# A change to a kernel

A Trainium2 kernel in raw Bass. Each change is traced through the code before it is run; then its result is given, and at the end why.

## The inputs

From the reference program:

~~~python
D_MODEL = 1024
BATCH = 1
SEQ = 256
DEPTH = 2
N_MIXERS = 2
N_MLSTM = (DEPTH + 1) // 2
N_HGRN = DEPTH // 2
CHUNK = 64
M_HEADS = 8
M_DV = D_MODEL // M_HEADS
M_DQK = M_DV // 2
M_QK = M_HEADS * M_DQK
M_V = M_HEADS * M_DV
M_PROJ = 2 * M_QK + 2 * M_V + 2 * M_HEADS
CONV_K = 4
IGATE_CAP = 15.0
HG_EXPAND = 128
HG_HEADS = D_MODEL // HG_EXPAND
HG_DK = HG_EXPAND
HG_DV = D_MODEL // HG_HEADS
HG_PROJ = 2 * HG_HEADS * HG_DK + 2 * D_MODEL
D_FF = 2816
N_EXPERTS = 8
TOP_K = 2
D_FF_EXPERT = D_FF // 2
EPS = 1e-6
NEG = -1e30
F_FLOOR = 1e-30
DEPTH_2 = 1
MEM_LEN = 256
MOBA_HEADS = 8
MOBA_HEAD_DIM = 64
MOBA_BLOCK = 256
MOBA_TOPK = 3
FOX_HEADS = 8
FOX_HEAD_DIM = 64
MEM_HEADS = 4
MEM_HEAD_DIM = 128
Q_BLOCK = 128
ROPE_THETA = 500000.0
ROPE_FRACTION_DIV = 4
N_BRANCHES = 3
D_FF_2 = ((-((-8 * D_MODEL) // 3)) + 255) // 256 * 256
NORM_EPS = 1e-6
MOBA_WIDTH = MOBA_HEADS * MOBA_HEAD_DIM
FOX_WIDTH = FOX_HEADS * FOX_HEAD_DIM
MEM_WIDTH = MEM_HEADS * MEM_HEAD_DIM
def setup_inputs(seed=0):
    out = dict(first_inputs(seed))
    for name, value in second_inputs(seed + 1).items():
        if name != "x":
            out[name + "_2"] = value
    return out
def setup_inputs(seed=0):
    import zlib
    import numpy as np
    out = dict(_drawn_inputs(seed))
    spreads = {}
    factors = {'norm1_w': 3.685,
     'norm2_w': 2.859,
     'm_i_bias': 8.0,
     'm_conv_b': 8.0,
     'm_norm_w': 6.537,
     'h_norm_w': 4.588,
     'g_q_moba_2': 4.199,
     'g_k_moba_2': 5.651,
     'g_q_fox_2': 4.697,
     'g_k_fox_2': 4.615,
     'g_q_mem_2': 8.0,
     'g_k_mem_2': 8.0,
     'g_mem_2': 5.847,
     'b_forget_2': 32.272}
    for name, (base, spread) in spreads.items():
        noise = np.random.default_rng([zlib.crc32(name.encode()), seed]).standard_normal(out[name].shape)
        drawn = base * np.exp(spread * noise) if base else spread * noise
        out[name] = jnp.asarray(drawn.astype(out[name].dtype))
    for name, factor in factors.items():
        out[name] = (out[name] * factor).astype(out[name].dtype)
    return out
~~~

## The kernel

This version passes the check below. Parts that the changes do not touch are left out, as marked.

~~~python
from contextlib import ExitStack
import numpy as np
import concourse.bass as bass
from concourse import mybir
SEQ, D = 256, 1024
KT = D // 128
TT = SEQ // 128
M_HEADS, M_DQK, M_DV = 8, 64, 128
M_QK, M_V = M_HEADS * M_DQK, M_HEADS * M_DV
H_HEADS, H_D = 8, 128
D_FF, N_EXPERTS = 2816, 8
D_GROUP = D_FF // 2
# ... lines 13 to 24 left out
C_ID, C_CAUSAL, C_CAUSALT, C_COS, C_SIN, C_FOX, C_RANK, C_LEVEL = 0, 128, 256, 384, 400, 416, 434, 448
# ... lines 26 to 67 left out
M_BEFORE = "wwaawwwwwwawawaa"
# ... lines 69 to 121 left out
def build(nc, t, out):
# ... lines 123 to 125 left out
    with ctx:
        ctx.enter_context(nc.allow_non_contiguous_dma(reason="small parameters"))
        def sb(name, shape, dt=fp):
            return ctx.enter_context(nc.sbuf_tensor(name, shape, dt))
        def sem(name):
            return ctx.enter_context(nc.semaphore(name))
# ... lines 132 to 134 left out
        X = sb("X", [128, TT, D])
        AH = sb("AH", [128, KT, SEQ], fr)
        AL = sb("AL", [128, KT, SEQ], fr)
# ... lines 138 to 147 left out
        mod = sb("mod", [128, 4, KT])
# ... lines 149 to 153 left out
        with ExitStack() as plain:
            AF = plain.enter_context(nc.sbuf_tensor("AF", [128, KT, SEQ], fp))
            TS = plain.enter_context(nc.sbuf_tensor("TS", [128, TT, D], fp))
# ... lines 157 to 163 left out
        ss, rs = col[:, 0:16], col[:, 16:32]
# ... lines 165 to 176 left out
        scl = col[:, 224:232]
# ... lines 178 to 186 left out
        ada_used = sem("ada_used")
        ada_sum, gate_in, late_gate = sem("ada_sum"), sem("gate_in"), sem("late_gate")
        ps_free = sem("ps_free")
# ... lines 190 to 194 left out
        cleared, ones_set, consts_set = sem("cleared"), sem("ones_set"), sem("consts_set")
        rows_t, vec_set, cond_set = sem("rows_t"), sem("vec_set"), sem("cond_set")
        x_ready, x_part, tile_used, f_high = sem("x_ready"), sem("x_part"), sem("tile_used"), sem("f_high")
        sq_done = sem("sq_done")
        ts_ready, tp_done, a_ready = sem("ts_ready"), sem("tp_done"), sem("a_ready")
# ... lines 200 to 215 left out
        e_gather, e_high, e_in = sem("e_gather"), sem("e_high"), sem("e_in")
# ... lines 217 to 219 left out
        fcum_set, qk_ready, qk_set = sem("fcum_set"), sem("qk_ready"), sem("qk_set")
        fox_set = sem("fox_set")
# ... lines 222 to 227 stand in the diff
            return ap.rearrange("p (i n) -> p i n", i=TT)
        qk = Z[:, 0:2048].rearrange("p (k t) -> p k t", k=KT)
# ... lines 230 to 239 left out
        flatT = TS[:, :, :].rearrange("p i n -> p (i n)")
# ... lines 241 to 320 left out
        def _(sp):
# ... lines 322 to 333 left out
            def m_unit(w, wm, k0, nk, c0, n=512):
                slot = load(w, wm[:, k0:k0 + nk, c0:c0 + n], nk * n, lambda r: r.rearrange("p (k n) -> p k n", k=nk))
                u, _ = w.next_unit()
                w.free_at[slot] = (w_lo, u + 1)
# ... lines 338 to 346 left out
            def m_matrix(w, wm, c0, chunks, kts=KT):
                for c in range(chunks):
                    for k0 in range(0, kts, 4):
                        m_unit(w, wm, k0, 4, c0 + 512 * c)
# ... lines 351 to 428 left out
            sp.dma_start(out_rows[:, :, 0:512], X[:, :, 0:512]).then_inc(out_done, 16)
            for i in range(TT):
                sp.wait_ge(out_ready, i + 2)
                sp.dma_start(out_rows[:, i, 512:D], X[:, i, 512:D]).then_inc(out_done, 16)
            sp.wait_ge(out_done, 48)
        @block.gpsimd
        def _(pool):
            pool.memset(ones[:, :], 1.0).then_inc(ones_set, 1)
# ... lines 437 to 441 left out
        def _(act):
# ... lines 443 to 450 left out
            act.dma_start(X[:, :, :], t["x"][0].rearrange("(i p) n -> p i n", p=128)).then_inc(x_in, 16)
# ... lines 452 to 475 left out
            def root(n, c0=0):
                roots[0] += 1
                act.wait_ge(root_in, roots[0])
                act.activation(rs[:, c0:c0 + n], rs[:, c0:c0 + n], ACT.Sqrt).then_inc(root_out, 1)
            halves_set = [0]
            def second_half(scale, shift=None, split=True):
# ... lines 482 to 485 left out
                for k in range(4):
# ... lines 487 to 489 left out
                    else:
                        ins = act.activation(AF[:, 4 + k, :], src, ACT.Identity, bias=shift[:, 4 + k:5 + k],
                                             scale=scale[:, 4 + k:5 + k])
# ... lines 493 to 496 left out
            def features_high(scale, qs=(0, 1)):
                n = halves_set[0]
                halves_set[0] += qs[-1]
                for q in qs:
                    act.wait_ge(tp_done, FEATURE_TPS[n] - 1 + q)
                    bank = 2 * ((FEATURE_PAIRS[n] - 1 + q) % 4)
                    for k in range(4):
                        kk = 4 * q + k
                        act.activation(AH[:, kk, :], ps[:, bank + k // 2, SEQ * (k % 2):SEQ * (k % 2) + SEQ], ACT.Identity,
                                       scale=scale if isinstance(scale, float) else scale[:, kk:kk + 1]).then_inc(f_high, 1)
# ... lines 507 to 535 left out
            def memory_load():
                act.dma_start(TS[:, :, :], t["mem_2"][0].rearrange("(i p) n -> p i n", p=128)).then_inc(mem_in, 16)
# ... lines 538 to 544 left out
            def memory_high(bank, q):
                for k in range(4):
                    kk = 4 * q + k
                    ins = act.activation(AH[:, kk, :], ps[:, bank + k // 2, SEQ * (k % 2):SEQ * (k % 2) + SEQ], ACT.Identity,
                                         scale=vec[:, V_GMEM + kk:V_GMEM + kk + 1])
# ... lines 550 to 559 left out
            def expert(v, e, tiles, last=False):
# ... lines 561 to 567 left out
                def output(c):
                    act.wait_ge(w_used, first + 12 + 3 * (c + 1))
                    bank = banks[12 + 2 * c]
                    act.activation(e_out_h[:, 0:tiles, 512 * c:512 * c + 512], ps[:, bank:bank + tiles, :],
                                   ACT.Copy).then_inc(e_set, 1)
# ... lines 573 to 579 left out
                for j in range(LEAD, 18 + LEAD):
# ... lines 581 to 597 left out
                    if j == 17:
                        output(0)
                    if j == 18:
                        output(1)
            def two_experts(v, e, last=False):
# ... lines 603 to 608 left out
                def output(x, c):
                    act.wait_ge(w_used, first + 18 * x + 12 + 3 * (c + 1))
                    act.activation(e_out_h[:, x, 512 * c:512 * c + 512], ps[:, banks[E_DOWN[x][c]], :], ACT.Copy)\
                       .then_inc(e_set, 1)
# ... lines 613 to 622 left out
                    act.activation(AH[:, 4 * q:4 * q + 4, :], features_of(banks[E_GATHER[q]], 4, TT), ACT.Copy)\
                       .then_inc(e_high, 1)
                if last:
# ... lines 626 to 631 stand in the diff
                        if j == 3 and x == 0:
                            act.wait_ge(place_tp, e + 1)
                            act.activation(place[:, :, :].rearrange("p j t -> p (j t)"), ps[:, banks[0], :], ACT.Copy)\
# ... lines 635 to 643 left out
                                next_input(0)
                            hidden_high(x, 2)
                        if j == 17:
# ... lines 647 to 653 stand in the diff
            w = Walk()
            act.wait_ge(x_in, 16)
            act.wait_ge(cleared, 2)
            for i in range(TT):
                act.activation(AF[:, 4 * i:4 * i + 4, :].rearrange("p k t -> p (k t)"), X[:, i, :], ACT.Square,
                               accum_out=ss[:, i:i + 1]).then_inc(sq_done, 1)
            act.dma_start(bias8[0:8, 0:1], t["m_i_bias"].rearrange("o h -> h o")).then_inc(small_in, 16)
            act.dma_start(bias8[32:40, 1:2], t["m_f_bias"].rearrange("o h -> h o")).then_inc(small_in, 16)
# ... lines 662 to 667 stand in the diff
                    if kind == "a":
                        skip_raw(w, 1)
                    else:
                        hi(w)
            take(M_BEFORE[0:1])
            act.dma_start(cst[:, C_ID + 128:], t["shape_consts"][:, C_ID + 128:]).then_inc(cst_in, 16)
            act.wait_ge(mod_set, 1)
            second_half(scl, mod[:, 0, :])
# ... lines 676 to 678 left out
            take(M_BEFORE[1:5])
            act.wait_ge(g_vec, 1)
            act.activation(rows[:, 0, :], rows[:, 0, :], ACT.Tanh, bias=bias8[0:8, 2:3], scale=1.0 / 15.0)
            link(act.activation(rows[:, 3, :], rows[:, 2, :], ACT.Exp, scale=-1.0))
            act.activation(rows[:, 3, :], rows[:, 3, :], ACT.Ln, bias=1.0).then_inc(g_act, 1)
            take(M_BEFORE[5:7])
            act.wait_ge(g_vec, 2)
            act.activation(rows[:, 7, :], rows[:, 7, :], ACT.Exp, scale=-1.0).then_inc(g_act, 1)
            take(M_BEFORE[7:9])
            for q in range(2):
                act.wait_ge(conv_done, q + 1)
                act.activation(qk[:, 4 * q:4 * q + 4, :], qk[:, 4 * q:4 * q + 4, :], ACT.Silu).then_inc(qk_silu, 1)
                take(M_BEFORE[9 + 2 * q:11 + 2 * q])
            def values_out(c):
# ... lines 693 to 699 left out
                act.sem_inc(ps_free, 1)
# ... lines 701 to 703 left out
            def output_gate(c):
                act.wait_ge(w_used, 10 + 2 * c)
                act.activation(og[:, :, 512 * c:512 * c + 512], ps[:, 6:8, :], ACT.Tanh, scale=0.5).then_inc(ogs_set, 1)
                act.wait_ge(ogs_set, c + 1)
                act.sem_inc(ps_free, 1)
# ... lines 709 to 718 left out
            for slot in range(M_HEADS + 1):
                if slot in (3, 7):
                    output_gate(slot // 4)
                if slot < M_HEADS:
# ... lines 723 to 727 left out
                    act.activation(em[:, h % 2, 256:384], ps[:, bank, 256:384], ACT.Exp, bias=gcol[:, 1, h:h + 1],
                                   scale=-1.0).then_inc(m_exp, 1)
# ... lines 730 to 791 left out
            def forget_out(c):
# ... lines 793 to 797 left out
                act.activation(hk[:, cut].rearrange("p (b n) -> p b n", b=2), src, ACT.Sigmoid, scale=-1.0).then_inc(u_free, 1)
                act.wait_ge(u_free, 2 * c + 1)
                act.wait_ge(h_vec, 2)
                for k in range(4 * c, 4 * c + 4):
                    one = slice(SEQ * k, SEQ * k + SEQ)
                    ins = act.activation(flatA[:, one], flatA[:, one], ACT.Identity, bias=lbc[:, k:k + 1],
                                         scale=lbc[:, 8 + k:9 + k])
# ... lines 805 to 842 left out
            def normed_high(c):
# ... lines 844 to 846 left out
                for k in range(4):
                    kk = 4 * c + k
                    act.activation(HH[:, kk, :], ps[:, bank + k // 2, SEQ * (k % 2):SEQ * (k % 2) + SEQ], ACT.Identity,
                                   scale=vec[:, V_HNORM + kk:V_HNORM + kk + 1]).then_inc(n_high, 1)
# ... lines 851 to 923 left out
            def memory_out(c):
# ... lines 925 to 927 left out
                act.sem_inc(ps_free, 1)
# ... lines 929 to 949 left out
            def block_out(j):
# ... lines 951 to 953 left out
                act.sem_inc(ps_free, 1)
            def transposed_out(n):
# ... lines 956 to 961 left out
                act.sem_inc(ps_free, 1)
# ... lines 963 to 967 left out
            def fox_rows():
                act.wait_ge(fcum_set, 1)
                for h in range(A_HEADS):
                    ins = act.activation(fox_l[:, h, :], fcum, ACT.Identity, bias=cst[:, C_FOX + 10 + h:C_FOX + 11 + h],
                                         scale=cst[:, C_FOX + 2 + h:C_FOX + 3 + h])
# ... lines 973 to 1001 left out
            def gate(u):
# ... lines 1003 to 1007 left out
                act.sem_inc(ps_free, 1)
# ... lines 1009 to 1028 left out
        def _(pe):
            w = Walk()
            stage = [0]
            def pair(w):
                p, bank = w.next_pair()
                at_least(pe, ps_free, p - 3)
                return bank
# ... lines 1036 to 1058 left out
            def m_unit(w, bank, k0, nk, kts, sh=AH, sl=AL, s0=0, n=512, tiles=TT, t0=0, between=lambda: None,
                       by_tile=False):
                u, h = w.next_unit()
                if sh is AH:
                    input_half(k0 // 4)
                pe.wait_ge(w_lo, u + 1)
                wh = whi[:, h, 0:nk * n].rearrange("p (k n) -> p k n", k=nk)
                wl = wlo[:, h, 0:nk * n].rearrange("p (k n) -> p k n", k=nk)
                for i in range(tiles):
                    for k in range(nk):
                        kk = k0 + k
                        cut = slice(128 * (t0 + i), 128 * (t0 + i + 1))
                        ins = three(ps[:, bank + i, 0:n], sh[:, s0 + kk, cut], sl[:, s0 + kk, cut], wh[:, k, :], wl[:, k, :],
                                    kk == 0, kk == kts - 1)
                    if i == 0:
                        between()
                        if by_tile:
                            ins.then_inc(tile_used, 1)
                ins.then_inc(w_used, 1)
            def m_matrix(w, chunks, by_tile=False):
                for c in range(chunks):
                    bank = pair(w)
                    for k0 in (0, 4):
                        m_unit(w, bank, k0, 4, KT, by_tile=by_tile and c == chunks - 1 and k0 == 4)
            def keep_busy(w, n, bank=None):
                if bank is None:
                    at_least(pe, ps_free, w.pair - 3)
                    bank = 2 * w.pb
                for _ in range(n):
                    pe.matmul(ps[:, bank, 0:SEQ], ident, ones[:, :], start=True, stop=True)
            def transposes(w, before=0):
                stage[0] += 1
                keep_busy(w, before)
                for q in range(2):
                    pe.wait_ge(ts_ready, 2 * stage[0] - 1 + q)
                    bank = pair(w)
                    for k in range(4):
                        for i in range(TT):
                            ins = pe.transpose(ps[:, bank + k // 2, SEQ * (k % 2) + 128 * i:SEQ * (k % 2) + 128 * (i + 1)],
                                               TS[:, i, 512 * q + 128 * k:512 * q + 128 * (k + 1)], ident)
                    ins.then_inc(tp_done, 1)
# ... lines 1100 to 1138 left out
            def memory_transposes(q, bank):
                pe.wait_ge(ts_ready, 2 * stage[0] + 1 + q)
# ... lines 1141 to 1145 left out
            def expert(w, e, tiles, last=False):
# ... lines 1147 to 1160 left out
                for c, (_, n) in enumerate(E_COLS):
                    for first in (True, False):
                        bank = pair(w)
                        for k0 in (0, 4):
                            if c == 0 and first:
                                pe.wait_ge(e_in, 2 * e + k0 // 4 + 1)
# ... lines 1167 to 1198 left out
                if last:
                    pe.wait_ge(e_in, 2 * e + 4)
            def two_experts(w, e, last=False):
# ... lines 1202 to 1220 left out
                for x in range(2):
# ... lines 1222 to 1224 left out
                    for c, (_, n) in enumerate(E_COLS):
                        gu_bank = pair(w)
                        for up in range(2):
                            for k0 in (0, 4):
                                if x == 0 and c == 0 and not up:
                                    pe.wait_ge(e_in, 2 * e + k0 // 4 + 1)
# ... lines 1231 to 1246 left out
                    for k0, nk in KS:
                        pe.wait_ge(e_hidden, 6 * e + 3 * x + 1 + k0 // 4)
                        m_unit(w, bank, k0, nk, FT, HH, HL, tiles=1, t0=x)
# ... lines 1250 to 1252 left out
                    for k0, nk in KS:
# ... lines 1254 to 1259 left out
                        m_unit(w, bank, k0, nk, FT, HH, HL, tiles=1, t0=x)
                if not last:
                    gather(w, TT, (1,))
# ... lines 1263 to 1287 stand in the diff
            t_unit(w, bank)
            pe.wait_ge(small_in, 4 * 16)
            for k in range(KT):
# ... lines 1291 to 1296 left out
            m_matrix(w, 1)
# ... lines 1298 to 1304 left out
            m_matrix(w, 1)
# ... lines 1306 to 1329 left out
            def m_gate_half(n):
                c, k0, i = n // 4, 4 * (n // 2 % 2), n % 2
                if i == 0:
                    if k0 == 0:
                        p, _ = w.next_pair()
                        if c:
                            pe.wait_ge(ps_free, p)
# ... lines 1337 to 1352 left out
            for slot in range(M_HEADS + 1):
# ... lines 1354 to 1359 left out
                if slot == M_HEADS - 1:
                    p, _ = w.next_pair()
                    pe.wait_ge(ps_free, p)
                    pe.wait_ge(ada_used, 16)
# ... lines 1364 to 1367 left out
            stage[0] += 1
            head_banks = pair(w), pair(w)
            def normed_half(q):
                bank = head_banks[q]
                for k in range(4):
                    for i in range(TT):
                        ins = pe.transpose(ps[:, bank + k // 2, SEQ * (k % 2) + 128 * i:SEQ * (k % 2) + 128 * (i + 1)],
                                           TS[:, i, 512 * q + 128 * k:512 * q + 128 * (k + 1)], ident)
                ins.then_inc(tp_done, 1)
            pe.wait_ge(hn_half, 1)
            normed_half(0)
            first_bank = pair(w)
            pe.wait_ge(ps_free, PAIR_HEADS)
# ... lines 1381 to 1390 stand in the diff
            sum_bank = pair(w)
            ada_cols(sum_bank, 0, acc[:, 1, :], 1024, 8)
            ada_cols(sum_bank, 8, acc[:, 2, :], 0, 8).then_inc(ada_sum, 1)
            transposes(w, 8)
            keep_busy(w, 4)
            new_input()
            assert w.pair == PAIR_FFN
            def second_gate():
                pe.wait_ge(ada_used, 29)
# ... lines 1400 to 1402 left out
            pe.wait_ge(ada_used, 32)
            ada_cols(pair(w), 0, acc[:, 0, :], 0, 16).then_inc(ada_sum, 1)
            transposes(w, 12)
            keep_busy(w, 4)
# ... lines 1407 to 1455 left out
            def gate_sums(c):
                n = H_STEPS.index((c, "g"))
                pe.wait_ge(l_free[n % 2], n // 2)
                pe.wait_ge(ada_used, 40 + 8 * c)
                sums, n0 = ((acc[:, 1, :], 0), (late_sums, 1024))[c]
                ada_rows(h_step_bank(n), sums, n0).then_inc(l_mm, 1)
            def column_sums(c):
                n = H_STEPS.index((c, "c"))
                pe.wait_ge(l_free[n % 2], n // 2)
                pe.wait_ge(ada_used, 40 + 8 * c)
# ... lines 1466 to 1479 left out
            for u in range(16):
                j = u // 2
                if u % 2 == 0:
                    pe.wait_ge(ps_free, PAIR_LEVELS - 3 + min(j, 1))
# ... lines 1484 to 1488 left out
                if u == 0:
                    pe.wait_ge(ps_free, PAIR_LEVELS)
# ... lines 1491 to 1526 left out
            keep_busy(w, 4)
# ... lines 1528 to 1532 left out
            keep_busy(w, 11)
            def experts(tiles):
                with pe.Fori(0, N_EXPERTS - 1) as e:
                    expert(w.after_groups(e, E_PAIRS), e, tiles)
                expert(w.after_groups(N_EXPERTS - 1, E_PAIRS), N_EXPERTS - 1, tiles, True)
            with pe.If(crowd > 0):
                experts(TT)
            with pe.Else():
                with pe.Fori(0, N_EXPERTS // 2 - 1) as e:
                    two_experts(w.after_groups(2 * e, E_PAIRS_2 // 2), e)
# ... lines 1543 to 1549 stand in the diff
                pe.wait_ge(ts_ready, 2 * stage[0] - 1 + q)
                bank = pair(w)
                for k in range(4):
                    for i in range(TT):
                        ins = pe.transpose(ps[:, bank + k // 2, SEQ * (k % 2) + 128 * i:SEQ * (k % 2) + 128 * (i + 1)],
                                           TS[:, i, 512 * q + 128 * k:512 * q + 128 * (k + 1)], ident)
                ins.then_inc(tp_done, 1)
            m_unit(w, bank, 4, 4, KT, between=lambda: mixed_transposes(0))
            mixed_transposes(1)
            keep_busy(w, 3)
# ... lines 1560 to 1570 left out
            for j in range(7):
                bank = pair(w)
                m_unit(w, bank, 0, 4, KT)
                if j >= 2:
                    qk_transposes(j - 2)
                m_unit(w, bank, 4, 4, KT)
# ... lines 1577 to 1586 left out
            pe.wait_ge(ps_free, w.pair)
# ... lines 1588 to 1645 left out
            def stream_half(u, i):
                kind, b, c, k0 = ATT_UNITS[u]
                if i == 0:
                    if kind == "b":
                        pe.wait_ge(t_y, 4 * b + 4)
                    if k0 == 0:
                        p, _ = w.next_pair()
                        pe.wait_ge(ps_free, p if u < ATT_INSIDE else p - 2)
# ... lines 1654 to 1685 left out
            pe.wait_ge(ps_free, w.pair)
            keep_busy(w, 3)
            pe.wait_ge(ts_ready, 2 * 8)
# ... lines 1689 to 1706 left out
        def _(dve):
            steps = [0]
            def link_count(n):
                dve.sem_inc(vec_step, n)
# ... lines 1711 to 1717 left out
            def free(w, ins):
                w.next_pair()
                ins.then_inc(ps_free, 1)
                dve.wait_ge(ps_free, w.pair)
# ... lines 1722 to 1732 left out
            def ada_unit(w, sums, k):
# ... lines 1734 to 1740 left out
                ins.then_inc(ada_used, 1)
                w.ada += 1
            def ada_two(w, sums, m):
# ... lines 1744 to 1751 left out
                dve.scalar_tensor_tensor(sums, two[:, 1, :], cond[:, 2 * m + 1:2 * m + 2], sums, ALU.mult, ALU.add)\
                   .then_inc(ada_used, 1)
                w.ada += 1
            def root(n, width, c0=0, first=None, whole=True):
# ... lines 1756 to 1762 left out
                dve.wait_ge(root_out, counts["root"])
# ... lines 1764 to 1768 left out
            counts = dict(half=0, set=0, high=0, root=0, sq=0, ts=0, tp=0, a=0)
            def row_scales(by_parts, whole=True):
                counts["sq"] += 2
                dve.wait_ge(sq_done, counts["sq"])
                if by_parts:
                    first = nt[:, 2:4]
                    link(dve.tensor_scalar(first, ss[:, 0:2], 1.0 / D, EPS, ALU.mult, ALU.add))
                    counts["sq"] += 2
                    dve.wait_ge(sq_done, counts["sq"])
                    root(2, D, first=first, whole=whole)
                else:
                    root(2, D, whole=whole)
            def normalise(src, by_parts=False):
                row_scales(by_parts, False)
                for q in range(2):
                    for i in range(TT):
                        cut = slice(512 * q, 512 * q + 512)
                        ins = dve.tensor_scalar(TS[:, i, cut], src[:, i, cut], rs[:, i:i + 1], nt[:, i:i + 1], ALU.mult, ALU.mult)
                    ins.then_inc(ts_ready, 1)
                counts["ts"] += 2
            def features_low(w, scale, qs=(0, 1), frees=(1, 1)):
                for q in qs:
                    counts["tp"] += 1
                    bank = bank_of(w)
                    for k in range(4):
                        kk = 4 * q + k
                        dve.wait_ge(f_high, counts["high"] + 2 * (k // 2) + 2)
                        ins = dve.scalar_tensor_tensor(AL[:, kk, :], ps[:, bank + k // 2, SEQ * (k % 2):SEQ * (k % 2) + SEQ],
                                                       scale if isinstance(scale, float) else scale[:, kk:kk + 1],
                                                       AH[:, kk, :].bitcast(fp), ALU.mult, ALU.subtract)
                    counts["high"] += 4
                    ins.then_inc(a_ready, 1)
                    counts["a"] += 1
                    dve.wait_ge(a_ready, counts["a"])
                    w.next_pair()
                    if frees[q]:
                        dve.sem_inc(ps_free, frees[q])
# ... lines 1806 to 1816 stand in the diff
                        assert w.pair == FEATURE_PAIRS[counts["half"] - 1]
                        w.next_pair()
                        dve.sem_inc(ps_free, 1)
                        if split:
                            dve.tensor_tensor(AL[:, 4:8, :], AF[:, 4:8, :], AH[:, 4:8, :].bitcast(fp), ALU.subtract)\
                               .then_inc(a_ready, 1)
                            counts["a"] += 1
                        continue
                    dve.wait_ge(tp_done, counts["tp"])
                    bank = bank_of(w)
                    for k in range(4):
                        kk = 4 * q + k
                        src = ps[:, bank + k // 2, SEQ * (k % 2):SEQ * (k % 2) + SEQ]
                        if shift is None:
                            ins = dve.tensor_scalar(AF[:, kk, :], src, scale[:, kk:kk + 1], None, ALU.mult)
                        else:
                            ins = dve.tensor_scalar(AF[:, kk, :], src, scale[:, kk:kk + 1], shift[:, kk:kk + 1],
                                                    ALU.mult, ALU.add)
                    free(w, ins)
                    if not split:
                        continue
                    half_ = slice(4 * q, 4 * q + 4)
                    link(dve.tensor_copy(AH[:, half_, :], AF[:, half_, :]))
                    dve.tensor_tensor(AL[:, half_, :], AF[:, half_, :], AH[:, half_, :].bitcast(fp), ALU.subtract)\
                       .then_inc(a_ready, 1)
                    counts["a"] += 1
                if not split:
                    dve.sem_inc(a_ready, 2)
                    counts["a"] += 2
                dve.wait_ge(a_ready, counts["a"])
            def norm_scale(scale_cols, norm_cols):
                link(dve.scalar_tensor_tensor(scl, scale_cols, 1.0, norm_cols, ALU.add, ALU.mult))
            def residual(w, c, used, gate=None, tile=None, s=None):
# ... lines 1850 to 1852 left out
                if tile is None:
                    dve.wait_ge(w_used, used)
                    if gate is None:
                        free(w, dve.tensor_tensor(X[:, :, cut], X[:, :, cut], ps[:, bank:bank + 2, :], ALU.add))
                        if s is not None:
                            dve.sem_inc(s, 1)
# ... lines 1859 to 1881 left out
                dve.sem_inc(ps_free, 1)
# ... lines 1883 to 1916 left out
            def groups(w, gate, tiles, s, side=lambda e, j: None, last=False, between=lambda: None,
                       hidden_out=lambda: None):
                first_unit, done = w.unit - LEAD, w.hidden
                for e in range(2):
# ... lines 1921 to 1923 left out
                    if e == 0:
# ... lines 1925 to 1928 left out
                        between()
# ... lines 1930 to 1937 left out
            dve.memset(col[:, :], 0.0).then_inc(cleared, 1)
            dve.memset(vx[:, :, :, 128:129].rearrange("p i h o -> p (i h) o"), 1.0)
            dve.wait_ge(cleared, 2)
# ... lines 1941 to 1952 stand in the diff
                        ada_unit(w, acc[:, 1, :], w.ada - 8)
                    elif kind == "a":
# ... lines 1955 to 1965 stand in the diff
            dve.wait_ge(cst_in, 32)
            dve.tensor_copy(identb[:, :], ident)
# ... lines 1968 to 1974 left out
            take(M_BEFORE[4:6])
# ... lines 1976 to 1982 left out
            take(M_BEFORE[6:7])
            def convolve(q):
# ... lines 1985 to 1999 left out
                dve.sem_inc(conv_done, 1)
# ... lines 2001 to 2009 left out
            dve.sem_inc(ps_free, 1)
# ... lines 2011 to 2032 left out
            def norm_heads(c):
                counts["sq"] += 1
                dve.wait_ge(sq_done, counts["sq"])
# ... lines 2036 to 2057 left out
            dve.sem_inc(heads_done, 1)
# ... lines 2059 to 2061 left out
            norm_heads(1).then_inc(ts_ready, 2)
# ... lines 2063 to 2078 left out
            dve.sem_inc(mod_set, 1)
# ... lines 2080 to 2090 left out
            dve.sem_inc(p2_set, 1)
# ... lines 2092 to 2140 left out
            def heads_out(c):
# ... lines 2142 to 2144 left out
                dve.tensor_copy(TS[:, :, 512 * c:512 * c + 512], ps[:, bank:bank + 2, :]).then_inc(head_out, 1)
                dve.wait_ge(head_out, M_HEADS + c + 1)
                dve.sem_inc(l_free[n % 2], 1)
            def heads_norm(c):
                counts["sq"] += 1
                dve.wait_ge(sq_done, counts["sq"])
# ... lines 2151 to 2156 left out
            def heads_gate(c):
                dve.wait_ge(u_free, 7 + c)
                cut = slice(512 * c, 512 * c + 512)
                dve.tensor_tensor(TS[:, :, cut], TS[:, :, cut], og[:, :, cut], ALU.mult).then_inc(n_ts, 1)
            def normed_low(c):
# ... lines 2162 to 2171 left out
                dve.sem_inc(l_free[n % 2], 1)
# ... lines 2173 to 2243 left out
            dve.sem_inc(heads_done, 1)
# ... lines 2245 to 2318 left out
            def memory_norm(j, at=(12, 13)):
                m, y, s = ms[:, 0:2], rs[:, 0:2], nt[:, 0:2]
                if j == 8:
                    counts["sq"] += 2
                    dve.wait_ge(sq_done, counts["sq"])
# ... lines 2324 to 2326 left out
                if j == 11:
                    dve.wait_ge(root_out, counts["root"])
# ... lines 2329 to 2332 left out
                if j in at:
# ... lines 2334 to 2337 left out
                    ins.then_inc(ts_ready, 1)
                    counts["ts"] += 1
            def memory_low(bank, q):
# ... lines 2341 to 2345 left out
                ins.then_inc(e_in, 1)
# ... lines 2347 to 2350 left out
            def expert_low(v, n, tiles, last=False):
                for q in range(2):
# ... lines 2353 to 2356 left out
                    else:
                        dve.tensor_tensor(low, features_of(bank_of(v), 4, tiles), high.bitcast(fp), ALU.subtract).then_inc(e_in, 1)
                    v.next_pair()
                    dve.wait_ge(e_in, n + q + 1)
                    dve.sem_inc(ps_free, 1)
            def expert(v, e, tiles, last=False):
                first = v.unit - LEAD
                def product(c):
# ... lines 2365 to 2373 left out
                    dve.sem_inc(ps_free, 2)
                def split(c):
# ... lines 2376 to 2382 left out
                    dve.sem_inc(ps_free, 1)
                def output_low(c):
                    dve.wait_ge(e_set, 2 * e + c + 1)
                    bank = bank_of(v)
                    cut = slice(512 * c, 512 * c + 512)
                    dve.tensor_tensor(e_out_l[:, 0:tiles, cut], ps[:, bank:bank + tiles, :],
                                      e_out_h[:, 0:tiles, cut].bitcast(fp), ALU.subtract).then_inc(e_low, 1)
                    v.next_pair()
                    dve.wait_ge(e_low, 2 * e + c + 1)
                    dve.sem_inc(ps_free, 1)
                def add_back(c):
# ... lines 2394 to 2400 left out
                    ins.then_inc(ps_free, 1)
                for j in range(LEAD, 18 + LEAD):
# ... lines 2403 to 2405 left out
                    if j == 3:
                        dve.wait_ge(place_set, e + 1)
                        v.next_pair()
                        dve.sem_inc(ps_free, 1)
# ... lines 2410 to 2416 left out
                    if j == 10:
                        product(1)
                        split(0)
                    if j == 13:
                        product(2)
                        split(1)
                    if j == 14:
                        expert_low(v, 2 * e + 2, tiles, last)
                        split(2)
                    if j == 17:
                        output_low(0)
                    if j == 18:
                        add_back(0)
                        output_low(1)
                if last:
                    gated(0)
                add_back(1)
            def two_experts(v, e, last=False):
                first = v.unit - LEAD
                banks = [2 * ((v.pb + i) % 4) for i in range(E_PAIRS_2)]
                def product(x, c):
# ... lines 2438 to 2443 left out
                    dve.sem_inc(ps_free, 2 if (x, c) == (1, 0) else 1)
                def split(x, c):
# ... lines 2446 to 2451 left out
                    if c != 1:
                        dve.sem_inc(ps_free, 2 if c == 0 else 1)
                def output_low(x, c):
                    dve.wait_ge(e_set, 4 * e + 2 * x + c + 1)
                    cut = slice(512 * c, 512 * c + 512)
# ... lines 2457 to 2463 stand in the diff
                    cut = slice(512 * c, 512 * c + 512)
                    for i in range(TT):
                        ins = dve.scalar_tensor_tensor(Y[:, i, cut], ps[:, bank + i, :], gate_cur[:, i, x:x + 1], Y[:, i, cut],
                                                       ALU.mult, ALU.add)
                    ins.then_inc(ps_free, 1)
                def next_low(q):
                    dve.wait_ge(e_high, 2 * e + 2 + q + 1)
                    if last:
                        memory_low(banks[E_GATHER[q]], q)
                        dve.wait_ge(e_in, 2 * e + 2 + q + 1)
                        if q == 0:
                            dve.sem_inc(ps_free, 1)
                        return
                    low, high = (a[:, 4 * q:4 * q + 4, :] for a in (AL, AH))
                    dve.tensor_tensor(low, features_of(banks[E_GATHER[q]], 4, TT), high.bitcast(fp), ALU.subtract)\
                       .then_inc(e_in, 1)
                    dve.wait_ge(e_in, 2 * e + 2 + q + 1)
                    dve.sem_inc(ps_free, 1)
                for x in range(2):
                    for j in range(LEAD, 18 + LEAD):
# ... lines 2484 to 2491 left out
                        if x == 0 and j == 3:
                            dve.wait_ge(place_set, e + 1)
                            dve.sem_inc(ps_free, 1)
# ... lines 2495 to 2501 left out
                        if j == 10:
                            product(x, 1)
                            split(x, 0)
                        if j == 13:
                            product(x, 2)
                            split(x, 1)
                        if j == 14:
                            if x:
                                next_low(0)
                            split(x, 2)
                        if j == 17:
# ... lines 2513 to 2521 stand in the diff
            choose_first()
            dve.wait_ge(g_act, 3)
# ... lines 2524 to 2535 left out
            base, before = steps[0], dict(counts)
            def one_expert(e, last=False):
                steps[0] = base + e * LINKS
                dve.wait_ge(ps_free, w.pair + e * E_PAIRS)
                expert(w.after_groups(e, E_PAIRS), e, TT, last)
            def one_pair(e, last=False):
                steps[0] = base + e * LINKS
                dve.wait_ge(ps_free, w.pair + e * E_PAIRS_2)
                two_experts(w.after_groups(2 * e, E_PAIRS_2 // 2), e, last)
            with dve.If(crowd > 0):
                with dve.Fori(0, N_EXPERTS - 1) as e:
                    one_expert(e)
                one_expert(N_EXPERTS - 1, True)
                links = steps[0]
            with dve.Else():
                counts.update(before)
                with dve.Fori(0, N_EXPERTS // 2 - 1) as e:
# ... lines 2553 to 2558 left out
            dve.wait_ge(ps_free, w.pair)
            dve.tensor_tensor(X[:, :, 0:512], X[:, :, 0:512], Y[:, :, 0:512], ALU.add).then_inc(x_ready, 1)
            for i in range(TT):
                link(dve.tensor_tensor(Y[:, i, 512:D], Y[:, i, 512:D], GB[:, 1, 512:D], ALU.mult))
                dve.tensor_tensor(X[:, i, 512:D], X[:, i, 512:D], Y[:, i, 512:D], ALU.add).then_inc(x_ready, 1)
# ... lines 2564 to 2602 left out
            def norm_block(n):
                blk, g0, dh = NORMED[n][:3]
                counts["sq"] += 1
                dve.wait_ge(sq_done, counts["sq"])
# ... lines 2607 to 2720 left out
            dve.sem_inc(ts_ready, 2)
# ... lines 2722 to 2747 left out
~~~

## The check

Each version is built for the chip and then run in the instruction-level simulator with its race detector on. The run must end, and the outputs must be finite and agree with the reference within bounds. A version can fail by a data race, a semaphore race, a deadlock, NaN or inf, wrong values, a read of memory that it has not written, or a refusal by the build. The simulator fills memory that was never written with NaN and refuses most reads of bytes that still belong to an earlier tile. The race detector takes semaphore waits and drains, with what follows from them, as order. Queue order serves between TensorE's matmuls and transposes, except in the row-tile case below; on another engine it does not order a compute instruction's write after an earlier compute instruction's read, whatever the distance. It also counts as data races, when nothing orders them, two engines on one PSUM bank and 32-partition quadrant, reads included; two matmuls from different row tiles of one tiling mode into one bank and quadrant; and two Pool instructions in which different Q7 cores both read or both write the same 16 partitions, the cores being counted from each operand's start partition. A wait on an engine's compute instruction covers its earlier compute instructions. Most reads of SBUF or PSUM bytes last written under another tensor's name are refused, padding included.

## Change 1, to the kernel above

~~~diff
--- before.py
+++ after.py
@@ -222,6 +222,7 @@
         t_s, t_max, t_exp, t_p, t_tp, t_pt, t_o, t_y = (sem("t_s"), sem("t_max"), sem("t_exp"), sem("t_p"),
                                                         sem("t_tp"), sem("t_pt"), sem("t_o"), sem("t_y"))
         g_tanh = sem("g_tanh")
+        first_scale = sem("first_scale")
         root_in, root_out = sem("root_in"), sem("root_out")
         out_ready, out_done = sem("out_ready"), sem("out_done")
         def tok(ap):
@@ -626,6 +627,8 @@
                     memory_load()
                 for x in range(2):
                     for j in range(LEAD, 18 + LEAD):
+                        if last and x and j == 19:
+                            output(x, 1)
                         hi(v, E_JOBS[j % 18])
                         if last and x == 0:
                             memory_norm(j)
@@ -647,7 +650,7 @@
                             output(x, 0)
                         if j == 18 and last and x:
                             next_input(1)
-                        if j == 19:
+                        if j == 19 and not (last and x):
                             output(x, 1)
                 if not last:
                     next_input(1)
@@ -662,6 +665,13 @@
             act.dma_start(wsm[:, :, 0:8], m_in[:, :, M_GATES:M_GATES + 8]).then_inc(small_in, 16)
             act.dma_start(wsm[:, :, 32:40], m_in[:, :, M_GATES + 8:M_GATES + 16]).then_inc(small_in, 16)
             root(2)
+            act.wait_ge(first_scale, 1)
+            act.wait_ge(rows_t, 1)
+            for q in range(2):
+                for i in range(TT):
+                    cut = slice(512 * q, 512 * q + 512)
+                    ins = act.activation(TS[:, i, cut], X[:, i, cut], ACT.Identity, scale=rs[:, i:i + 1])
+                ins.then_inc(ts_ready, 1)
             skip_raw(w, 8)
             def take(order):
                 for kind in order:
@@ -1263,25 +1273,27 @@
                 put_back(pair(w), 1, 1)
                 if last:
                     pe.sem_inc(ps_free, N_EXPERTS * E_PAIRS - N_EXPERTS // 2 * E_PAIRS_2)
-                    pe.wait_ge(e_in, 2 * e + 4)
+                    pe.wait_ge(e_in, 2 * e + 3)
             pe.wait_ge(cst_in, 16)
             pe.wait_ge(c_in, 16)
             bank = pair(w)
             ada_bank = pair(w)
             pe.transpose(ps[:, ada_bank + 1, 0:8], TS[V_C:V_C + 8, 1, 0:128], cst[V_C:V_C + 8, C_ID + V_C:C_ID + V_C + 8])\
               .then_inc(c_tp, 1)
+            pe.wait_ge(ones_set, 1)
+            keep_busy(w, 28)
             pe.wait_ge(rows_in, 11 * 16)
             pe.transpose(ps[:, bank, 0:128], TS[:, 1, 0:128], ident)
             pe.transpose(ps[:, bank + 1, 0:96], TS[0:96, 1, 128:256], cst[0:96, C_ID:C_ID + 96]).then_inc(rows_t, 1)
-            pe.wait_ge(ones_set, 1)
-            keep_busy(w, 4)
-            for n in (5, 6, 7):
-                pe.wait_ge(ada_used, n)
-                keep_busy(w, 4)
+            keep_busy(w, 12)
+            pe.wait_ge(ada_used, 5)
+            keep_busy(w, 6)
+            transposes(w)
+            pe.wait_ge(ada_used, 7)
+            keep_busy(w, 4, ada_bank + 1)
             pe.wait_ge(ada_used, 8)
             ada_cols(ada_bank, 0, acc[:, 0, :], 0, 16).then_inc(ada_sum, 1)
-            transposes(w)
-            keep_busy(w, 8)
+            keep_busy(w, 14)
             new_input()
             gate_bank = pair(w)
             bank = pair(w)
@@ -1381,10 +1393,10 @@
             keep_busy(w, 7, first_bank)
             new_input()
             m_unit(w, first_bank, 0, 4, KT)
+            pe.wait_ge(ts_ready, 2 * stage[0])
+            normed_half(1)
             second_bank = pair(w)
             m_unit(w, second_bank, 0, 4, KT)
-            pe.wait_ge(ts_ready, 2 * stage[0])
-            normed_half(1)
             m_unit(w, first_bank, 4, 4, KT)
             m_unit(w, second_bank, 4, 4, KT, by_tile=True)
             pe.wait_ge(ada_used, 20)
@@ -1543,7 +1555,10 @@
                 two_experts(w.after_groups(N_EXPERTS - 2, E_PAIRS_2 // 2), N_EXPERTS // 2 - 1, True)
             w = w.after_groups(N_EXPERTS, E_PAIRS)
             stage[0] += 2
-            m_matrix(w, 1)
+            bank = pair(w)
+            m_unit(w, bank, 0, 4, KT)
+            pe.wait_ge(e_in, 2 * N_EXPERTS + 2)
+            m_unit(w, bank, 4, 4, KT)
             bank = pair(w)
             m_unit(w, bank, 0, 4, KT)
             def mixed_transposes(q):
@@ -1806,11 +1821,10 @@
                 if qs[-1]:
                     assert w.pair == FEATURE_PAIRS[counts["half"]] + 1
                     counts["half"] += 1
-            def to_features(w, scale, shift=None, split=True, between=lambda: None):
+            def to_features(w, scale, shift=None, split=True):
                 for q in range(2):
                     counts["tp"] += 1
                     if q:
-                        between()
                         counts["half"] += 1
                         counts["set"] += 1
                         dve.wait_ge(half_set, counts["set"])
@@ -1941,12 +1955,15 @@
             dve.wait_ge(cond_set, 1)
             for k in range(KT):
                 ada_unit(w, acc[:, 0, :], k)
+                if k == 4:
+                    row_scales(False)
+                    dve.sem_inc(first_scale, 1)
+                    counts["ts"] += 2
             dve.wait_ge(rows_t, 1)
             dve.tensor_copy(vec[:, :], ps[:, 0, 0:128]).then_inc(vec_set, 1)
             free(w, dve.tensor_copy(adab[:, :], ps[:, 1, 0:96]))
             dve.wait_ge(vec_set, 1)
             dve.tensor_scalar(vec[:, V_MNORM:V_MNORM + 8], vec[:, V_MNORM:V_MNORM + 8], 0.5, None, ALU.mult)
-            normalise(X)
             def take(order):
                 for kind in order:
                     if kind == "a" and w.ada < 16:
@@ -1955,11 +1972,12 @@
                         ada_two(w, acc[:, 2, 0:D], w.ada - 16)
                     else:
                         lo(w)
+            take(M_BEFORE[0:1])
             dve.wait_ge(ada_sum, 1)
             columns(w, 0, 0, 0)
             norm_scale(mod[:, 1, :], vec[:, V_NORM1:V_NORM1 + 8])
             dve.sem_inc(mod_set, 1)
-            to_features(w, scl, mod[:, 0, :], between=lambda: take(M_BEFORE[0:1]))
+            to_features(w, scl, mod[:, 0, :])
             dve.wait_ge(small_in, 4 * 16)
             link(dve.tensor_scalar(bias8[0:8, 2:3], bias8[0:8, 0:1], 1.0 / 15.0, None, ALU.mult))
             take(M_BEFORE[1:4])
@@ -2457,7 +2475,8 @@
                     dve.tensor_tensor(e_out_l[:, x, cut], ps[:, banks[E_DOWN[x][c]], :], e_out_h[:, x, cut].bitcast(fp),
                                       ALU.subtract).then_inc(e_low, 1)
                     dve.wait_ge(e_low, 4 * e + 2 * x + c + 1)
-                    dve.sem_inc(ps_free, 2 if last and x and c else 1)
+                    if not (last and x and c):
+                        dve.sem_inc(ps_free, 1)
                 def add_back(x, c):
                     dve.wait_ge(e_back, 4 * e + 2 * x + c + 1)
                     bank = banks[E_BACK[x][c]]
@@ -2513,9 +2532,10 @@
                             output_low(x, 0)
                         if j == 18:
                             add_back(x, 0)
+                            output_low(x, 1)
                             if last and x:
                                 next_low(1)
-                            output_low(x, 1)
+                                dve.sem_inc(ps_free, 2)
                 if not last:
                     next_low(1)
                     add_back(1, 1)
~~~

### Trace

1. The diff, hunk by hunk.
- New semaphore `first_scale`.
- ACT `two_experts`: for the last pair with x=1, `output(x, 1)` moves ahead of `hi` at j==19.
- ACT start: waits `first_scale` and `rows_t`, writes TS from X scaled by rs, increments `ts_ready` twice.
- PE end of `two_experts`: the last wait drops from `e_in` 2e+4 to 2e+3.
- PE start: keep_busy counts change, `transposes` moves before `ada_cols`, and one keep_busy goes to bank `ada_bank + 1`.
- PE heads: `normed_half(1)` moves before `second_bank`.
- PE after the experts: `m_matrix(w, 1)` is opened up, with a wait `e_in` >= 2*N_EXPERTS + 2 between halves.
- DVE: `between` removed from `to_features`; `row_scales(False)` placed at k==4; `normalise(X)` removed; `take(M_BEFORE[0:1])` moved up.
- DVE `output_low`, `next_low`: order swapped and the `ps_free` increment of 2 moved.

2. Is the new TS write ordered? The old contents are rows brought in by DMA. PE waits `c_in` and `rows_in`, transposes them, and the last transpose increments `rows_t`. ACT waits `rows_t`, which also covers the earlier `c_tp` transpose of the same queue. X was awaited by `act.wait_ge(x_in, 16)`. The write is ordered after its earlier readers.

3. Is the value the same? `normalise` multiplied by rs and nt, because it asked for `whole` False. `row_scales(False)` passes by_parts=False with `whole=True`, so rs should carry the whole factor. The body of `root` is left out. The operand form (Identity with a per-partition scale) also stands in `features_high`. The Trainium skill's ScalarE page gives scale as a `[128,1]` pointer operand.

4. Can the start deadlock? DVE does units k=0..4, so `ada_used` is 5, then `row_scales`: it waits `sq_done` 2, which ACT gives before `root(2)`. ACT's root meets DVE's root, then ACT waits `first_scale`. PE reaches `rows_t` without any DVE work. PE then waits `ada_used` 5 and `ts_ready` 1 and 2, both from ACT. DVE meanwhile goes on to k=5..7 with no need of those transposes. `take(M_BEFORE[0:1])` is "w", one `lo`, fed by ACT's `take(M_BEFORE[0:1])`, which precedes ACT's `mod_set` wait. No cycle appears.

5. Banks at the start: bank=0, ada_bank=2, and w.pair is 2, so the first keep_busy calls use bank 4. `transposes` takes pairs 2 and 3 (banks 4 to 7). `keep_busy(w, 4, ada_bank + 1)` writes bank 3, which held the `c_tp` result. DVE starts its units after `cond_set`, and PE waits `ada_used` 7 first, so the conditioning vector has been consumed. `keep_busy(w, 14)` has w.pair=4, hence waits `ps_free` 1 and uses bank 0. That increment rides on the `adab` copy, behind the `vec` copy on the same engine. This closes.

6. `ts_ready` now gets 1 and 2 from ACT and later values from DVE. DVE's next increment follows `tp_done` of these transposes, which PE issues only after seeing ACT's increments. The two sources are ordered, and so is DVE's later reuse of rs.

7. Heads: `pe.wait_ge(ts_ready, 2 * stage[0])` now stands before the `second_bank` unit. `norm_heads(1).then_inc(ts_ready, 2)` waits on squares and a root; printed lines show no dependence on that unit's `w_used`. `head_banks[1]` was claimed before. Some lines are left out, but no failure shows.

8. Last pair, ACT and DVE. ACT at j==18 does `next_input(1)`, then at j==19 `output(1, 1)`, which waits only on PE units of this pair. DVE at j==18 does `add_back(1, 0)`, `output_low(1, 1)`, `next_low(1)`, then adds 2 to `ps_free`. Before, `next_low(1)` gave none in the last pair and `output_low` gave 2. The total is equal, and both tiles have been waited for when the 2 is added.

9. The `e_in` wait after the branches. In `expert` the count is two per expert: for e=7, `expert_low(v, 2 * e + 2, tiles, last)` waits n+q+1, that is 17 and 18. PE's `pe.wait_ge(e_in, 2 * e + 4)` there is 18. So on the crowded branch `2 * N_EXPERTS + 2` = 18 is met.

10. The same count in `two_experts`. The Else branch runs e=0..2 and then `N_EXPERTS // 2 - 1` = 3. The first pair waits `2 * e + k0 // 4 + 1`: 1 and 2. A middle pair, e=1, adds 5 and 6 through `next_low`. The last, e=3, has `dve.wait_ge(e_in, 2 * e + 2 + q + 1)`: 9 for q=0 and 10 for q=1. The wait that the diff reduces was 2*3+4 = 10 and becomes 9. So `e_in` ends at 10 on this branch.

11. Does anything lift 10 to 18? PE's last block raises another semaphore: `pe.sem_inc(ps_free, N_EXPERTS * E_PAIRS - N_EXPERTS // 2 * E_PAIRS_2)`. It does so because the branches differ in `ps_free`. No such line for `e_in` is printed, and the diff adds none. In the printed lines of the passing code no wait on `e_in` follows the branches; each is inside its own branch with its own e, so no equalising was required. Six DVE lines (2553 to 2558), from inside the Else block on, are left out; an increment there is not shown.

12. Consequence on the Else branch: PE runs the k0=0 unit, then stands at `pe.wait_ge(e_in, 18)` with the value at 10. The next PE work never issues, and ACT and DVE then wait on its `w_used`. The branch is taken when `crowd > 0` is false. 256 tokens with top 2 of 8 experts average 64 per expert, within the one tile that a paired expert handles (`tiles=1, t0=x`). The crowd count itself is computed in lines left out.

13. Weighing. The riskiest new access, ACT's TS write, closes by `act.wait_ge(rows_t, 1)`. The `ps_free` move balances. The wait for 18 against a printed total of 10 is the one count that does not agree, and it is met on every schedule of the paired branch. What could save it is an increment in the left-out Else lines, or inputs that always crowd. The forecast is a hang of PE after the experts.

Verdict before the run: it deadlocks (chance of passing: 36 in 100).

### Result

The version deadlocked.

~~~text
DeadlockException: Deadlock detected!
simulate(): machine quiescent with 8 timeline(s) still parked — deadlock:
  The program has branches, so an instruction said to be still to come may never run.
  Core 0: PE is stuck at I-8494 (EventSemaphore, just before kernel.py:1047): e_in (Sem181) is 10 and must be >= 18. DVE I-11943 (TensorTensor, kernel.py:2376) would have added 1, but DVE has gone past it and it hasn't run.
  Core 0: ACT is stuck at I-2026 (Activation, kernel.py:469): w_used (Sem108) is 217 and must be >= 218. PE I-8518 (Matmult, kernel.py:1049) would add 1, but comes 24 instructions after I-8494, where PE is stuck; 56 more instructions would add to it.
  Core 0: DVE is stuck at I-12645 (TensorScalarPtr, kernel.py:1790): sq_done (Sem136) is 24 and must be >= 26. ACT I-2032 (Activation, kernel.py:942) would add 1, but comes 3 instructions after I-2026, where ACT is stuck; 13 more instructions would add to it.
  Core 0: SP is stuck at I-471 (DMACopy, kernel.py:329): w_lo (Sem107) is 220 and must be >= 221. DVE I-12663 (TensorTensor, kernel.py:1743) would add 1, but comes 11 instructions after I-12645, where DVE is stuck; 71 more instructions would add to it.
  Core 0: PL is stuck at I-13507 (EventSemaphore, just after kernel.py:441): barrier_Pool_Activation_PE_DVE_SP_gather (Sem96) is 0 and must be >= 4. SP I-13504 (Drain, just after kernel.py:433) would add 1, but comes 89 instructions after I-471, where SP is stuck; 3 more instructions would add to it
~~~

## Trying a fix

Steps 9 to 12 found it: PE at I-8494 sees `e_in` 10 and wants 18. The paired branch lacks eight increments. DVE must supply them after `next_low(1)` waits for 10; issued earlier by PE, they could satisfy that wait.

~~~diff
--- before.py
+++ after.py
@@ -2536,4 +2536,5 @@
                             if last and x:
                                 next_low(1)
+                                dve.sem_inc(e_in, N_EXPERTS)
                                 dve.sem_inc(ps_free, 2)
                 if not last:
~~~

The added 8 takes the paired branch from 10 to 18, the total the crowded branch already reaches. It follows DVE's waits for 9 and 10, so PE's wait for 18 implies that both low halves are written, and PE's wait for 9 stays ordered. The main risk is a fault after the experts that the deadlock hid, or a left-out later use of `e_in`. Neither shows in the printed lines, so a pass is likely. Chance of passing: 85 in 100.

The patched version passed the check.

The run confirms that the paired branch now gets past PE's wait and ends within bounds; the crowded branch was not taken, so its total rests on arithmetic, and the patched version was not run on a chip. The patch cures the fault and gives up no part of the change. The "must" above is too strong: increments from another engine, ordered after the ones that DVE's wait for 10 counts, would be safe too. Restoring `2 * e + 4` in `two_experts` and dropping the later wait would, by the printed lines, also serve (not run), but loses the first unit's earlier start.

## Why change 1 failed

The rule is the code's arithmetic: a wait above the final count never ends. Before the change each branch waited with its own e, `2 * e + 4`, so unequal totals did no harm; the wait placed after the branches compares both with one number. The Trainium skill's hang page names unsatisfiable semaphore waits as a usual cause, so a chip taking this branch would hang too (not run).

The trace in hindsight. The forecast was right. Steps 10 to 12 decided it, and their counts hold. One detail of step 12 is false: "ACT and DVE then wait on its `w_used`". ACT does, but DVE is parked on `sq_done`, behind ACT. Steps 3 and 7 rested on left-out lines, as did step 5's remark on the conditioning vector. The result settles the doubts of steps 11 and 12: the unseen Else lines did not raise `e_in` to 18, and the paired branch ran. The patched version keeps the start-up reordering of steps 2 to 6 unchanged.

To carry over. When a semaphore wait is moved out of a runtime branch to code that both branches reach, compute the semaphore's final value in each branch; if they differ, keep a wait with its own count in each branch, wait on something both raise equally, or equalise them with increments ordered after the earlier waits on that semaphore or after the increments that those waits count.
